# A change to a kernel

A Trainium2 kernel in raw Bass. Each change is traced through the code before it is run; then its result is given, and at the end why.

## The inputs

From the reference program:

~~~python
D_MODEL = 2048
BATCH = 1
SEQ = 256
DEPTH = 2
CHUNK = 64
N_MIXERS = 2
Q_BLOCK = 128
MLA_HEADS = 16
QK_NOPE = 128
QK_ROPE = 64
V_HEAD = 128
Q_LORA = 512
KV_LORA = 512
ROPE_THETA = 10000.0
MLA_QK = QK_NOPE + QK_ROPE
MLA_WIDTH = MLA_HEADS * V_HEAD
MLA_IN = Q_LORA + KV_LORA + QK_ROPE + MLA_WIDTH
ML_HEADS = 8
ML_QK = 128
ML_V = 256
ML_QK_WIDTH = ML_HEADS * ML_QK
ML_WIDTH = ML_HEADS * ML_V
CONV_W = 4
ML_IN = 2 * ML_QK_WIDTH + 2 * ML_WIDTH + 2 * ML_HEADS + ML_WIDTH
ALPHA = (2 * DEPTH) ** 0.25
BETA = (8 * DEPTH) ** -0.25
EPS = 1e-6
DEPTH_2 = 1
HEAD_DIM = 128
N_HEADS_A = D_MODEL // 256
N_KV_A = max(1, N_HEADS_A // 4)
N_HEADS_B = D_MODEL // 256
GRID_W = 64
NA_ROWS = 8
NA_COLS = 16
ROPE_AXIS_DIM = HEAD_DIM // 2
D_FF = -(-(8 * D_MODEL) // (3 * 256)) * 256
NORM_EPS = 1e-6
D_IN = sum(IN_SPLITS)
_drawn_inputs = setup_inputs
def setup_inputs(seed=0):
    out = dict(first_inputs(seed))
    for name, value in second_inputs(seed + 1).items():
        if name != "x":
            out[name + "_2"] = value
    return out
def setup_inputs(seed=0):
    import zlib
    import numpy as np
    out = dict(_drawn_inputs(seed))
    spreads = {}
    factors = {'mla_q_norm': 8.0,
     'mla_kv_norm': 8.0,
     'ml_conv_b': 8.0,
     'ml_head_norm': 8.0,
     'b_ada_2': 3.21,
     'norm1_w_2': 8.0,
     'q_norm_w_2': 8.0,
     'k_norm_w_2': 8.0,
     'nat_rpb_2': 8.0,
     'norm2_w_2': 3.644}
    for name, (base, spread) in spreads.items():
        noise = np.random.default_rng([zlib.crc32(name.encode()), seed]).standard_normal(out[name].shape)
        drawn = base * np.exp(spread * noise) if base else spread * noise
        out[name] = __import__('jax').numpy.asarray(drawn.astype(out[name].dtype))
    for name, factor in factors.items():
        out[name] = (out[name] * factor).astype(out[name].dtype)
    return out
~~~

## The kernel

This version passes the check below. Parts that the changes do not touch are left out, as marked.

~~~python
from contextlib import ExitStack
import concourse.bass as bass
from concourse import mybir
import numpy as np
ALU = mybir.AluOpType
ACT = mybir.ActivationFunctionType
AX_X = mybir.AxisListType.X
F32 = mybir.dt.float32
F32R = mybir.dt.float32r
I32 = mybir.dt.int32
P = 128
SEQ = 256
TOK = SEQ // P
D = 2048
KD = D // P
COLS = 1024
HALF = 512
RING = 4
# ... lines 19 to 27 left out
GRID_W, NA_COLS, REL_R, REL_C = 64, 16, 6, 31
PAD_ROWS = GRID_W - NA_COLS
HD_SCALE = float(HD) ** -0.5
# ... lines 31 to 36 stand in the diff
    PACK[_name] = (sum(n for _, n in PACK.values()), _n)
N_PACK = sum(n for _, n in PACK.values())
CONST = {}
# ... lines 40 to 59 left out
B_MERGE = B_VB + 16
B_WO = B_MERGE + 96
B_FFN = B_WO + 32
B_DOWN = B_FFN + 16 * FFN_PASSES
TURN_PLAN = (
    "c:dve kr@0:act krt@0:act krT@0:act z1@1:act cT@0:split8 qr@1:act qn0@0:act qn1@1:act qrT@0:dve kn0@1:dve "
    "kn1@0:act v0@1:act v1@0:act z0@1:act mo0@1:dve mo1@0:dve "
# ... lines 67 to 73 stand in the diff
LAST_IN_GROUP = {}
FREED = {}
SPLIT_BASE = {}
# ... lines 77 to 85 left out
    SPLIT_BASE[_name] = _total[_kind]
    _total[_kind] += int(_who[len(_kind):] or 1)
    FREED[_name] = (_kind, _total[_kind])
LAST_BLOCK = {"c": B_Z, "z1": B_QR, "qr": B_QN, "qn0": B_QN + 4, "qn1": B_KN, "kn0": B_KN + 4, "kn1": B_V,
              "v0": B_V + 4, "v1": B_Z0, "z0": B_MO, "mo0": B_MO + 16, "mo1": B_CONV, "mlq": B_CONV + 16,
              "mlk": B_VOZ, "lo0": B_LO + 16, "lo1": B_QA, "qa": B_KVA, "kva": B_QB, "qb": B_KB, "kb": B_VB,
              "vb": B_MERGE, "wo0": B_WO + 16, "wo1": B_FFN, "down0": B_DOWN + KF, "down1": B_DOWN + 2 * KF}
for _n, _name in enumerate(("mv0", "mv1", "mo_0", "mo_1", "mz0", "mz1")):
    LAST_BLOCK[_name] = B_VOZ + 16 * (_n + 1)
for _name, _end in (("ga0", 16), ("ga1", 32), ("gb0", 48), ("gb1", 64), ("oa0", 72), ("ob0", 80), ("oa1", 88),
                    ("ob1", 96)):
    LAST_BLOCK[_name] = B_MERGE + _end
# ... lines 98 to 112 stand in the diff
for _slot in range(48):
    _q, _r = divmod(_slot, 16)
    if (_q < 2 and _r in (12, 13)) or (_q > 0 and _r in (0, 1)):
# ... lines 116 to 132 left out
ADA_FIRST = {}
for _name, _n in ADA_BESIDE.items():
    ADA_FIRST[_name] = sum(ADA_BESIDE[_m] for _m in ADA_FIRST)
N_UNITS = sum(ADA_BESIDE.values()) // KD
def two_block_kernel(nc, positions, x, xT, pack, const, gate_b, qk_norm, rpbT, mla_w_in, mla_w_qb, mla_w_kvb,
# ... lines 138 to 141 left out
    with ExitStack() as ctx:
        def at(name, kb, shape, dt=F32):
            return nc.alloc_sbuf_tensor_at(name, shape, dt, offset=BASE + int(kb * K))
# ... lines 145 to 149 left out
        XH = at("XH", 48, [P, KD, SEQ], F32R)
        XL = at("XL", 64, [P, KD, SEQ], F32R)
        X = at("X", 80, [P, TOK, D])
        ada_raw = at("ada_raw", 96, [P, RING, HALF])
# ... lines 154 to 200 left out
        kva_tok = at("kva_tok", 176, [P, TOK, 4, HD])
        kaT = at("kaT", 180, [P, N_KV, SEQ])
        na_bias = at("na_bias", 182, [P, GRID_W, N_A, REL_R])
# ... lines 204 to 209 stand in the diff
        regrouped = [at(f"regrouped{p}", 160 + 4 * p if p < FFN_PASSES - 1 else 200, [P, COLS])
                     for p in range(FFN_PASSES)]
        product_rows = nc.dram_tensor("product_rows", [FFN_PASSES, P, COLS], F32, kind="Internal").ap()
# ... lines 213 to 216 left out
        tmp = at("tmp", 200, [P, COLS])
# ... lines 218 to 265 left out
        ps = ctx.enter_context(nc.psum_tensor("ps", [P, 8 * HALF], F32))
# ... lines 267 to 271 left out
        tile_split = sem("tile_split")
# ... lines 273 to 275 left out
        rows_moved = sem("rows_moved")
        freed_sem = {"act": sem("act_freed"), "dve": sem("dve_freed"), "split": tile_split, "taps": taps_done,
                     "product": product_done}
        ada_landed = [sem(f"ada_landed{i}") for i in range(RING)]
        ada_used = sem("ada_used")
# ... lines 281 to 284 left out
        def ev(name):
            if name not in events:
                events[name] = sem("e_" + name)
            return events[name]
# ... lines 289 to 303 left out
        def col(name, k):
            o = PACK[name][0] + k
# ... lines 306 to 311 stand in the diff
            return ev("three_quarters"), THREES.index(name) + 1
        def complete(name):
            if name in BANKS_BEFORE:
                return tiles_turned, BANKS_BEFORE[name] + 4
            return (block_done, LAST_BLOCK[name]) if name in LAST_BLOCK else (turn_done, TURN_COUNT[name])
        def grp(name):
            return GROUP[name] * 4 * HALF
# ... lines 319 to 327 left out
        def acc_part(u):
            vec, part = u // 4, (u % 4) * HALF
            if vec in (2, 5):
                return acc_g[:, part:part + HALF], 1 if vec == 2 else 3
            return acc_s[:, vec % 3, part:part + HALF], 0 if vec < 2 else 2
        flat = "p a b -> p (a b)"
        COPIES = {"ada1a": P, "ada1": P // 2, "ada2": P // 2}
        def columns(name, n):
            o = grp(name) + KD * n * COPIES[name]
            return ps[:, o:o + KD * COPIES[name]].rearrange("p (k c) -> p k c", k=KD)[:, :, 0]
        x_starts = (0, 2, 4, 8, 12, KD)
# ... lines 339 to 347 stand in the diff
        @block.sync
        def _(sp):
            def rows(w, k):
                return w[bass.ds(k * P, P), :] if not isinstance(k, int) else w[k * P:(k + 1) * P, :]
            def stream(n0, nb, source):
                first = 0
                if n0 == 0:
                    for j in range(RING):
                        dst, src = source(j, j)
                        if j == 0:
                            sp.dma_start(dst[:, HALF:COLS], src[:, HALF:COLS]).then_inc(w_landed[j], 16)
                        else:
                            sp.dma_start(dst, src).then_inc(w_landed[j], 16)
# ... lines 361 to 363 left out
                    for j in range(RING, nb):
                        if j % RING == 0:
                            load_x(j // RING + 1)
                        dst, src = source(j, j % RING)
                        sp.wait_ge(lo_ready, j - RING + 1)
                        sp.dma_start(dst, src).then_inc(w_landed[j % RING], 16)
                    return
                with sp.Fori(first, nb // RING) as g:
                    for j in range(RING):
                        dst, src = source(RING * g + j, j)
                        sp.wait_ge(lo_ready, n0 + RING * g + j - RING + 1)
                        sp.dma_start(dst, src).then_inc(w_landed[j], 16)
# ... lines 376 to 401 left out
            def load(name, dst, src):
                sp.dma_start(dst, src).then_inc(ev(name), 16)
# ... lines 404 to 406 left out
            def blocks(n0, nb, w, c0, beside):
# ... lines 408 to 431 left out
            def second_constants(b):
                if b == 14:
                    sp.wait_ge(tile_split, SPLIT_BASE["yTb"] + 8)
# ... lines 435 to 479 left out
            for c in range(2):
                for q in range(c, 2):
                    cols_ = slice(q * COLS + c * HALF, q * COLS + (c + 1) * HALF)
                    sp.wait_ge(ev(f"result{q}"), 2 + c - q)
                    sp.dma_start(out[0, P:2 * P, cols_], X[:, 1, cols_]).then_inc(ev("stored"), 16)
            sp.wait_ge(ev("stored"), 96)
        @block.gpsimd
        def _(pool):
            def load(name, dst, src):
                pool.dma_start(dst, src).then_inc(ev(name), 16)
# ... lines 490 to 494 left out
            def ada_units(u0, u1):
                def four(u, g, wait):
                    for j in range(RING):
                        if wait:
                            pool.wait_ge(ada_used, 16 * u + (RING * g + (j - RING + 1)))
                        pool.dma_start(ada_raw[:, j, :],
                                       w_ada[0][bass.ds((RING * g + j) * P, P), bass.ds(u * HALF, HALF)]) \
                            .then_inc(ada_landed[j], 16)
                if u0 == 0:
                    four(0, 0, False)
                    with pool.Fori(1, KD // RING) as g:
                        four(0, g, True)
                    u0 = 1
# ... lines 508 to 513 stand in the diff
                pool.wait_ge(acc_zero, zeroed)
                pool.dma_start(acc[0:1, :], b_ada[0:1, b0:b0 + n]).then_inc(bias_landed, 16)
            pool.wait_ge(block_done, 2)
# ... lines 517 to 535 left out
            pool.wait_ge(*complete("gates"))
# ... lines 537 to 546 left out
            ada_units(10, 12)
            pool.wait_ge(*complete("ada1"))
            pool.wait_ge(tile_split, SPLIT_BASE["hTa"] + 5)
            init_acc(acc_s[:, :, :].rearrange(flat), 3 * D, 2 * D, 20)
            pool.wait_ge(ev("padded"), 96)
            for qc in range(GRID_W):
# ... lines 553 to 583 stand in the diff
            def link(ins):
                own[0] += 1
                ins.then_inc(s_act, 1)
                act.wait_ge(s_act, own[0])
            def hi_block(n, j, count):
# ... lines 589 to 591 left out
                nc.scalar.copy(hi[:, j, :], raw[:, j, :]).then_inc(hi_ready, 1)
            def first4(n0):
                for j in range(RING):
                    hi_block(n0 + j, j, landed(n0 + j, j))
            def first3(n0):
                for j in range(RING - 1):
                    hi_block(n0 + j, j, landed(n0 + j, j))
            def fourth(n0):
                hi_block(n0 + 3, 3, landed(n0 + 3, 3))
# ... lines 601 to 605 left out
            def rest_blocks(n0, b0, b1, before=lambda b: None):
                for b in range(b0, b1):
                    before(b)
                    hi_block(n0 + b, b % RING, landed(n0 + b, b % RING))
            def turn(name):
                act.wait_ge(*complete(name))
                return grp(name)
            def bank_turned(name, n):
                act.wait_ge(tiles_turned, BANKS_BEFORE[name] + n + 1)
# ... lines 615 to 631 left out
            def operand_part(names, part, event, gain, shift, after_second=lambda: None, after_fourth=lambda: None):
                name = names[part]
                g = grp(name)
                for k in range(8):
# ... lines 636 to 642 left out
                    if kk >= 4 and kk % 2 == 0:
                        act.wait_ge(tile_split, SPLIT_BASE[names[0]] + kk // 2)
# ... lines 645 to 660 left out
            def x_hi(q):
                act.wait_ge(ev(f"xT{q}"), 16)
                nc.scalar.copy(XH[:, x_part(q), :], xT_raw[:, x_part(q), :]).then_inc(ev("x_hi"), 1)
# ... lines 664 to 666 left out
            nc.scalar.copy(hi[:, 0, 0:HALF], raw[:, 0, 0:HALF]).then_inc(ev("hi0_half"), 1)
            act.wait_ge(w_landed[0], 16)
            nc.scalar.copy(hi[:, 0, HALF:COLS], raw[:, 0, HALF:COLS]).then_inc(hi_ready, 1)
# ... lines 670 to 673 left out
            def inputs_before(b):
                if b % RING == 0:
                    x_hi(b // RING + 1)
                if b == 15:
                    act.wait_ge(ev("small1"), 16)
                    nc.scalar.copy(small_parts[:, :, 0, :], small_raw[:, :, :]).then_inc(ev("small_hi"), 1)
# ... lines 680 to 692 left out
            def key_rope_before(b):
                if b == 9:
                    act.wait_ge(*complete("kr"))
                    nc.scalar.copy(krf[:, :], ps[:, grp("kr"):grp("kr") + SEQ]).then_inc(freed_sem["act"], 1)
# ... lines 697 to 722 left out
            act.wait_ge(*complete("qrT"))
# ... lines 724 to 737 left out
            def mla_copy(h):
# ... lines 739 to 741 left out
                nc.scalar.copy(probT[:, :], ps[:, mla_turned:mla_turned + 3 * P]).then_inc(A1["copied"], 1)
            def mla_hi(h):
                act.wait_ge(A1["backed"], h + 1)
                nc.scalar.copy(YH[:, mla_head(h), :], ps[:, mla_back:mla_back + SEQ]).then_inc(A1["hi"], 1)
# ... lines 746 to 748 left out
            for k in range(24):
# ... lines 750 to 753 left out
                if k == 7:
                    act.wait_ge(*half_of("z0"))
                    nc.scalar.copy(z_tok[:, 0, 0:COLS], T("z0", 0)).then_inc(ev("z0_freed0"), 1)
                if k == 8:
                    act.wait_ge(*complete("z0"))
                    nc.scalar.copy(z_tok[:, 1, 0:COLS], T("z0", 1)).then_inc(freed_sem["act"], 1)
# ... lines 760 to 789 left out
            nc.scalar.copy(mods[:, 0, :], columns("ada1a", 0)).then_inc(freed_sem["act"], 1)
# ... lines 791 to 813 left out
            nc.scalar.copy(small_parts[:, :, 0, :], small_raw[:, :, :]).then_inc(ev("small_hi"), 1)
# ... lines 815 to 855 left out
            for name, k0, b0, b1 in (("yTa", 0, 3, 9), ("yTb", 8, 9, 16)):
                for k in range(0 if k0 else 2, 8):
# ... lines 858 to 860 left out
                    nc.scalar.mul(XH[:, k0 + k, :], ps[:, o:o + SEQ], col("head_norm", k0 + k)).then_inc(M2["hi"], 1)
# ... lines 862 to 875 left out
            def row_copy(q):
                cols_ = slice(q * COLS, (q + 1) * COLS)
                nc.scalar.copy(X[:, 0, cols_], ps[:, row0_at(q):row0_at(q) + COLS]).then_inc(ev("row_copied"), 1)
# ... lines 879 to 888 left out
            for q in range(2):
                cols_ = slice(q * COLS, (q + 1) * COLS)
# ... lines 891 to 928 left out
            def blk_exps(p):
# ... lines 930 to 943 left out
                if p >= 2:
# ... lines 945 to 947 left out
                    nc.scalar.copy(H[:, hh, :], ps[:, value_slot:value_slot + SEQ]).then_inc(A3["hi"], 1)
            def gate_half(name, tok, dst):
                if tok == 0:
                    act.wait_ge(*half_of(name))
                    nc.scalar.copy(dst[:, 0, :], T(name, 0)).then_inc(ev(name + "_freed0"), 1)
                else:
                    act.wait_ge(*complete(name))
                    nc.scalar.copy(dst[:, 1, :], T(name, 1)).then_inc(freed_sem["act"], 1)
            for slot in range(48):
# ... lines 957 to 965 left out
                if slot in (38, 40, 42, 44):
                    q, tok = divmod((slot - 38) // 2, 2)
                    act.wait_ge(ev(("ga0", "ga1")[q] + "_freed0"), 1)
                    act.wait_ge(freed_sem["act"], FREED[("ga0", "ga1")[q]][1])
# ... lines 970 to 972 left out
            each_tok("gb0", lambda t: sig_b[0][:, t, :], ACT.Sigmoid)
            rest(B_MERGE + 48, 16)
            first4(B_MERGE + 64)
            each_tok("gb1", lambda t: sig_b[1][:, t, :], ACT.Sigmoid)
            rest(B_MERGE + 64, 8)
# ... lines 978 to 996 stand in the diff
            scratch = lambda t, q: h_norm[:, t, q * COLS:(q + 1) * COLS]
            sqrt_table()
            half_squares(1, "x3", scratch, (0,))
# ... lines 1000 to 1002 left out
            half_squares(1, "x3", scratch, (1,))
# ... lines 1004 to 1006 left out
            act.wait_ge(freed_sem["dve"], FREED["ada2"][1])
            operand_part(("h2Ta", "h2Tb"), 0, "h2_full", *modulated)
# ... lines 1009 to 1019 stand in the diff
            operand_part(("h2Ta", "h2Tb"), 1, "h2_full", *modulated)
            rest_blocks(B_FFN, 8, 16)
            for p in range(FFN_PASSES):
# ... lines 1023 to 1038 left out
            def result(tok, cols_):
                nc.scalar.mul(X[:, tok, cols_], X[:, tok, cols_], ry[:, tok:tok + 1]).then_inc(ev("result0"), 1)
# ... lines 1041 to 1057 left out
        def _(dve):
# ... lines 1059 to 1067 left out
            def lo_block(n, j):
                dve.wait_ge(hi_ready, n + 1)
                nc.vector.tensor_tensor(lo[:, j, :], raw[:, j, :], hi[:, j, :].bitcast(F32), ALU.subtract) \
                  .then_inc(lo_ready, 1)
            def ada_block(u, k):
# ... lines 1073 to 1076 left out
                else:
                    dve.wait_ge(ada_used, m)
                dve.wait_ge(ada_landed[m % RING], 16 * (m // RING + 1))
                nc.vector.scalar_tensor_tensor(out=acc, in0=ada_raw[:, m % RING, :], scalar=c_act[:, k:k + 1], in1=acc,
                                               op0=ALU.mult, op1=ALU.add).then_inc(ada_used, 1)
            def first4(n0):
                for j in range(RING):
                    lo_block(n0 + j, j)
            def first3(n0):
                for j in range(RING - 1):
                    lo_block(n0 + j, j)
# ... lines 1088 to 1094 left out
            def rest_blocks(n0, b0, b1, nb, name=None, hooks=(), before=lambda b: None, beside=None):
                name, start = beside or (name, 0)
                nb -= start
                count = ADA_BESIDE.get(name, 0)
                for b in range(b0, b1):
                    before(b)
                    lo_block(n0 + b, b % RING)
                    done = b - start - RING
                    for m in range(count * done // (nb - RING), count * (done + 1) // (nb - RING)):
                        ada_block((ADA_FIRST[name] + m) // KD, (ADA_FIRST[name] + m) % KD)
                    if done < len(hooks):
                        hooks[done]()
# ... lines 1107 to 1112 stand in the diff
            def rsqrt(n, scale, src, event=None, at=0):
                a, y, t = ra[:, at:at + n], ry[:, at:at + n], rt[:, at:at + n]
                if n == 1:
# ... lines 1116 to 1207 left out
            def split_operand(part, event, n0, first_lo=False):
                for k, n in ((0, 1), (1, 1), (2, 2), (4, 2), (6, 2)) if part == 0 else ((k, 2) for k in range(8, 16, 2)):
# ... lines 1210 to 1215 left out
                    nc.vector.tensor_tensor(l, src, h.bitcast(F32), ALU.subtract).then_inc(tile_split, 1)
# ... lines 1217 to 1219 left out
            def x_lo(q):
                dve.wait_ge(ev("x_hi"), q + 1)
                nc.vector.tensor_tensor(XL[:, x_part(q), :], xT_raw[:, x_part(q), :],
                                        XH[:, x_part(q), :].bitcast(F32), ALU.subtract).then_inc(ev("x_lo"), 1)
            x_lo(0)
            dve.wait_ge(ev("hi0_half"), 1)
            nc.vector.tensor_tensor(lo[:, 0, 0:HALF], raw[:, 0, 0:HALF], hi[:, 0, 0:HALF].bitcast(F32),
                                    ALU.subtract).then_inc(ev("lo0_half"), 1)
            dve.wait_ge(hi_ready, 1)
            nc.vector.tensor_tensor(lo[:, 0, HALF:COLS], raw[:, 0, HALF:COLS], hi[:, 0, HALF:COLS].bitcast(F32),
                                    ALU.subtract).then_inc(lo_ready, 1)
# ... lines 1231 to 1268 left out
            def key_lo():
                dve.wait_ge(ev("small_hi"), 1)
                nc.vector.tensor_tensor(small_parts[:, :, 1, :], small_raw[:, :, :],
                                        small_parts[:, :, 0, :].bitcast(F32), ALU.subtract).then_inc(ev("small_lo"), 1)
# ... lines 1273 to 1303 left out
            dve.wait_ge(tiles_turned, BANKS_BEFORE["cT"] + 1)
# ... lines 1305 to 1587 left out
            def split_y(name, k0, ks):
                for k in ks:
# ... lines 1590 to 1594 left out
                    nc.vector.scalar_tensor_tensor(out=XL[:, k0 + k, :], in0=ps[:, o:o + SEQ],
                                                   scalar=col("head_norm", k0 + k),
                                                   in1=XH[:, k0 + k, :].bitcast(F32), op0=ALU.mult, op1=ALU.subtract) \
                      .then_inc(tile_split, 1)
            dve.wait_ge(tiles_turned, BANKS_BEFORE["yTa"] + 1)
# ... lines 1600 to 1632 left out
            def normalise_second(halves):
                for half in halves:
                    cols_ = slice(half * COLS, (half + 1) * COLS)
# ... lines 1636 to 1645 left out
            def x2_rows(tok):
                for q in range(2):
                    cols_ = slice(q * COLS, (q + 1) * COLS)
# ... lines 1649 to 1708 left out
            def wait_tables():
                dve.wait_ge(ev("tables2"), 64)
                dve.wait_ge(freed_sem["act"], FREED["qa"][1])
# ... lines 1712 to 1753 left out
            def blk_lo(h):
                H, L, hh = blk_head(h)
                dve.wait_ge(A3["hi"], h + 1)
                nc.vector.tensor_tensor(L[:, hh, :], ps[:, value_slot:value_slot + SEQ],
                                        H[:, hh, :].bitcast(F32), ALU.subtract).then_inc(A3["lo"], 1)
# ... lines 1759 to 1779 left out
            def merge_columns(name, q, first_done):
                for tok in range(TOK):
                    if tok == 0:
                        dve.wait_ge(*first_done)
                    else:
                        dve.wait_ge(freed_sem["dve"], FREED[name][1])
# ... lines 1786 to 1798 stand in the diff
                    first4(n0)
                    turn(name)
                q = n // 2
                sig = (sig_a, sig_b)[n % 2]
                dve.wait_ge(*((freed_sem["act"], FREED["gb" + str(q)][1]) if n % 2 else (ev("gate_a"), 2 * q + 2)))
                for tok in range(TOK):
# ... lines 1805 to 1811 stand in the diff
                    if tok == 0 and n == 3:
                        ins.then_inc(ev("ob1_first"), 1)
                    elif tok == 0:
                        first_tok = mark(ins)
# ... lines 1816 to 1830 stand in the diff
                if tok == 0:
                    link(ins)
# ... lines 1833 to 1835 left out
                nc.vector.tensor_tensor(xs, xs, tmp[:, :], ALU.add).then_inc(ev(event), 1)
                dve.wait_ge(ev(event), 2 * q + tok + 1)
            def gated_residual(name, q, row, event):
# ... lines 1839 to 1845 stand in the diff
            rest(B_WO + 16, 16, "wo1")
            dve.wait_ge(*half_of("wo1"))
            gated_token("wo1", 1, 0, g_row, "x3")
            rms_token(0, 5, None)
            turn("wo1")
            gated_token("wo1", 1, 1, g_row, "x3")
# ... lines 1852 to 1858 left out
            def ffn_product(p):
                up = gate_up(grp(f"ffn{p}"))[:, :, 1, :]
                t = tmp[:, :].rearrange("p (t n) -> p t n", t=TOK)
# ... lines 1862 to 1872 stand in the diff
                                        regrouped[p][:, :].rearrange("p (a f s) -> p a f s", a=4, s=32),
                                        by_quarter(FH, p).bitcast(F32), ALU.subtract).then_inc(product_split, 1)
# ... lines 1875 to 1877 left out
            for p in range(FFN_PASSES):
# ... lines 1879 to 1903 left out
            def last_quarter(c):
                dve.wait_ge(*(complete("down1") if c else three_of("down1")))
                cols_ = slice(COLS + c * HALF, COLS + (c + 1) * HALF)
# ... lines 1907 to 1909 left out
                nc.vector.tensor_tensor(X[:, 1, cols_], X[:, 1, cols_], t, ALU.add).then_inc(ev("x4"), 1)
# ... lines 1911 to 1919 left out
            for c in range(2):
                cols_ = slice(COLS + c * HALF, COLS + (c + 1) * HALF)
# ... lines 1922 to 1925 left out
        def _(pe):
            mm = nc.tensor.matmul
            def start(name):
                if LAST_IN_GROUP[name] is not None:
                    kind, n = FREED[LAST_IN_GROUP[name]]
                    pe.wait_ge(freed_sem[kind], n)
# ... lines 1932 to 1944 left out
            def token_major(name, n0, nb, H, L, need=None, width=COLS, per_block=1, blocks=None,
                            then=lambda b: None, half_done=False, first_free=None, second_free=None):
                b0, b1 = blocks or (0, nb)
                g = start(name) if b0 == 0 and first_free is None else grp(name)
                if first_free is not None:
                    pe.wait_ge(*first_free)
                for b in range(b0, b1 - RING if half_done else b1):
                    pe.wait_ge(lo_ready, n0 + b + 1)
                    for sub in range(per_block):
                        if need is not None:
                            pe.wait_ge(*need(b * per_block + sub))
                        for tok in range(TOK):
                            if first_free is not None and b == 0 and tok == 1:
                                start(name)
                                if second_free is not None:
                                    pe.wait_ge(*second_free)
                            ins = token_part(g, nb * per_block, H, L, b, tok, per_block, sub)
                    ins.then_inc(block_done, 1)
                    then(b)
                if half_done:
                    for b in range(b1 - RING, b1):
                        pe.wait_ge(lo_ready, n0 + b + 1)
                        if need is not None:
                            pe.wait_ge(*need(b))
                        ins = token_part(g, nb, H, L, b, 0)
                    ins.then_inc(ev("first_half"), 1)
                    if half_done == "quarters":
                        for b in range(b1 - RING, b1):
                            ins = token_part(g, nb, H, L, b, 1, cs=(0,))
                        ins.then_inc(ev("three_quarters"), 1)
                    for b in range(b1 - RING, b1):
                        token_part(g, nb, H, L, b, 1, cs=(1,) if half_done == "quarters" else None) \
                            .then_inc(block_done, 1)
# ... lines 1978 to 2020 left out
            def transposes(name, tiles, waits={}):
                g = start(name)
                for n, (o, src) in enumerate(tiles):
                    if n in waits:
                        pe.wait_ge(*waits[n])
                    ins = nc.tensor.transpose(ps[0:src.shape[1], g + o:g + o + P], src, ident[:, :])
                    if name in BANKS_BEFORE and n % 4 == 3:
                        ins.then_inc(tiles_turned, 1)
                if name not in BANKS_BEFORE:
                    done(ins)
# ... lines 2031 to 2042 left out
            def operand_tiles(src, k0):
                return [(k * SEQ + tok * P, src[:, tok, (k0 + k) * P:(k0 + k + 1) * P])
                        for k in range(8) for tok in range(TOK)]
# ... lines 2046 to 2067 left out
            token_major("c", B_C, 16, XH, XL, lambda k: (ev("x_lo"), k // 2 + 1 if k < 4 else k // 4 + 2),
                        blocks=(2, 16))
# ... lines 2070 to 2084 left out
            transposes("cT", operand_tiles(c_tok, 0))
# ... lines 2086 to 2096 left out
            def mla_scores(h):
# ... lines 2098 to 2103 left out
                for blk, (o, nk) in enumerate(MLA_UNITS):
                    t = slice(blk * P, (blk + 1) * P)
                    dst = ps[:, mla_score + o:mla_score + o + nk]
# ... lines 2107 to 2208 left out
            x1_tiles = chunks_ready("x1Ta")
# ... lines 2210 to 2212 left out
            transposes("x1Tb", operand_tiles(X, 8))
# ... lines 2214 to 2264 left out
            token_major("mz1", B_VOZ + 80, 16, XH, XL, then=lambda b: heads_after(16 + b),
                        first_free=(ev("mz0_first"), 1))
            pe.wait_ge(M2["w"], ML_H)
            pe.wait_ge(M2["y"], 8)
            y_tiles = lambda k: (tile_split, SPLIT_BASE["yTa"] + k + 1)
            transposes("yTa", operand_tiles(oz, 0)[:8])
            token_major("lo0", B_LO, 16, XH, XL, y_tiles, blocks=(0, 1), first_free=(ev("mz1_first"), 1))
            transposes("yTa", operand_tiles(oz, 0)[8:], {0: (M2["h"], 15), 4: (M2["h"], 16)})
            token_major("lo0", B_LO, 16, XH, XL, y_tiles, blocks=(1, 7))
            pe.wait_ge(M2["y"], 16)
            transposes("yTb", operand_tiles(oz, 8))
            token_major("lo0", B_LO, 16, XH, XL, y_tiles, blocks=(7, 16))
            token_major("lo1", B_LO + 16, 16, XH, XL, half_done=True)
            def ada_row(name, units):
                g = start(name)
                pe.wait_ge(ada_used, 16 * units)
# ... lines 2281 to 2308 left out
            h_tiles = chunks_ready("hTa")
            token_major("qa", B_QA, 16, XH, XL, h_tiles, blocks=(0, 5), first_free=(ev("row_copied"), 1),
                        second_free=(ev("row_copied"), 2))
            pe.wait_ge(ev("h_norm0"), 2)
            pe.wait_ge(ev("h_norm1_rest"), 1)
            transposes("hTb", operand_tiles(h_norm, 8))
            token_major("qa", B_QA, 16, XH, XL, h_tiles, blocks=(5, 16))
# ... lines 2316 to 2330 left out
            def blk_head_step(p):
                if p == 0:
                    pe.wait_ge(freed_sem["act"], FREED["vb"][1])
# ... lines 2334 to 2394 left out
            pe.wait_ge(A3["lo"], 2 * N_A)
            token_major("gb1", B_MERGE + 48, 16, XH, XL)
# ... lines 2397 to 2409 stand in the diff
            start("h2Ta")
            turn_first("h2Ta", h_norm, h2_ready, [(k, t) for k in range(8) for t in range(TOK)])
            h2_tiles = chunks_ready("h2Ta")
            token_major("ffn0", B_FFN, 16, XH, XL, h2_tiles, blocks=(0, 5))
            pe.wait_ge(ev("h_norm0"), 4)
            pe.wait_ge(ev("h_norm1"), 3)
            transposes("h2Tb", operand_tiles(h_norm, 8))
# ... lines 2417 to 2445 left out
def kernel(**inputs):
# ... lines 2447 to 2473 left out
    for n, (shape, dtype) in enumerate(_OUTS):
        aps.append(nc.dram_tensor(f"out_{n}_dram", shape, mybir.dt.from_np(np.dtype(dtype)),
                                  kind="ExternalOutput").ap())
# ... lines 2477 to 2479 left out
~~~

## The check

Each version is built for the chip and then run in the instruction-level simulator with its race detector on. The run must end, and the outputs must be finite and agree with the reference within bounds. A version can fail by a data race, a semaphore race, a deadlock, NaN or inf, wrong values, a read of memory that it has not written, or a refusal by the build. The simulator fills memory that was never written with NaN and refuses most reads of bytes that still belong to an earlier tile.

## Change 1, to the kernel above

~~~diff
--- before.py
+++ after.py
@@ -31,6 +31,7 @@
 D_FF = 5632
 KF = D_FF // P
 FFN_PASSES = D_FF // HALF
+REGROUPED = ("m0", "m1a", "m1b",) + tuple(f"ffn{_p}" for _p in range(FFN_PASSES))
 PACK = {}
 for _name, _n in (("q_norm", 4), ("kv_norm", 4), ("ln_w0", 16), ("ln_b0", 16), ("head_norm", 16), ("conv_w", 64),
                   ("conv_b", 16), ("norm1", 16), ("norm2", 16), ("c", 16)):
@@ -67,7 +68,7 @@
     "ada1a@1:act x1Ta@1:split5 mlq@0:taps8 x1Tb:split4 mlk@1:taps8 mv0:act gates:dve mv1@1:act mo_0:act mo_1:act mz0:act mz1@0:act "
     "yTa:split8 lo0:dve yTb:split8 lo1@1:dve "
     "ada1@0:dve hTa@0:split5 qa@1:act hTb@0:split4 kva@0:act qb:act kb:act g1@0:act qaT@0:act kaT@0:act vb@1:act "
-    "ga0@0:act ga1@0:act gb0@0:act gb1:act oa0:dve ob0:dve oa1:dve ob1:dve mTa:split4 wo0:dve mTb:split4 wo1@0:dve "
+    "ga0@0:act ga1@0:act gb0@0:act gb1:act oa0:dve ob0:dve oa1:dve ob1:dve wo0:dve wo1@0:dve "
     "ada2@1:dve h2Ta:split5 ffn0:product1 h2Tb@0:split4 ffn1@0:product1").split() \
     + [f"ffn{i}:product1" for i in range(2, FFN_PASSES)] + ["down0:dve", "g2:act", "down1@1:dve"]
 GROUP = {}
@@ -98,15 +99,15 @@
 for _p in range(FFN_PASSES):
     LAST_BLOCK[f"ffn{_p}"] = B_FFN + 16 * (_p + 1)
 BANKS_BEFORE = {_name: 4 * _n for _n, _name in enumerate(
-    ("cT", "x1Ta", "x1Tb", "yTa", "yTb", "hTa", "hTb", "mTa", "mTb", "h2Ta", "h2Tb"))}
+    ("cT", "x1Ta", "x1Tb", "yTa", "yTb", "hTa", "hTb", "h2Ta", "h2Tb"))}
 TURN_COUNT = {}
 for _name in GROUP:
     if _name not in LAST_BLOCK and _name not in BANKS_BEFORE:
         TURN_COUNT[_name] = len(TURN_COUNT) + 1
 ADA_BESIDE = {"z1": 16, "kv": 12, "z0": 16, "mo0": 16, "mo1": 14, "mlq": 0, "mlk": 4, "mv0": 16, "mv1": 20, "mo_0": 20,
               "mo_1": 20, "mz0": 6, "mz1": 6, "lo0": 8, "lo1": 10,
-              "qa": 8, "kb": 12, "vb": 16, "ga0": 12, "ga1": 12, "gb0": 12, "gb1": 16, "oa0": 6, "ob0": 6, "oa1": 6,
-              "ob1": 6, "wo0": 12, "wo1": 12}
+              "qa": 8, "kb": 12, "vb": 16, "ga0": 12, "ga1": 12, "gb0": 12, "gb1": 16, "oa0": 7, "ob0": 8, "oa1": 5,
+              "ob1": 2, "wo0": 13, "wo1": 13}
 for _p in range(1, 9):
     ADA_BESIDE[f"ffn{_p}"] = 8
 CASTS = {}
@@ -204,6 +205,16 @@
         prob2 = at("prob2", 194, [P, 4, SEQ])
         probT2 = at("probT2", 198, [P, 2, SEQ])
         merged = sig_a
+        merged_turned = (at("merged_turned0", 72, [P, 2 * COLS]), at("merged_turned1", 144, [P, 2 * COLS]))
+        merged_regrouped = (at("merged_regrouped0", 56, [P, 2 * COLS]), at("merged_regrouped1", 128, [P, 2 * COLS]))
+        merged_rows = nc.dram_tensor("merged_rows", [2, P, 2 * COLS], F32, kind="Internal").ap()
+        MERGED = {"m0": (0, 8), "m1a": (8, 4), "m1b": (12, 4)}
+        def merged_part(ms, name):
+            k, n = MERGED[name]
+            return ms[k // 8][:, k % 8 * SEQ:(k % 8 + n) * SEQ]
+        def operand_part_of(m, name):
+            k, n = MERGED[name]
+            return by_quarter(m, k // n, n)
         FH = at("FH", 112, [P, KF, SEQ], F32R)
         FL = at("FL", 156, [P, KF, SEQ], F32R)
         squares_turned = at("squares_turned", 156, [P, FFN_PASSES, COLS])
@@ -306,6 +317,10 @@
             return pk[:, o:o + 1]
         HALVES = ("z0", "mo1", "lo1", "ga0", "ga1", "ob1", "wo1", "down1")
         THREES = ("mo1", "down1")
+        def squares_of(name):
+            return ev("squares_turned"), REGROUPED.index(name) + 1
+        def rows_of(name):
+            return rows_moved, 80 * (REGROUPED.index(name) + 1)
         def half_of(name):
             return ev("first_half"), HALVES.index(name) + 1
         def three_of(name):
@@ -339,9 +354,11 @@
         X_PARTS = len(x_starts) - 1
         def x_part(q):
             return slice(x_starts[q], x_starts[q + 1])
-        def by_quarter(m, p):
-            return m[:, 4 * p:4 * p + 4, :].rearrange("p f (t a e) -> p a f t e", t=TOK, a=4) \
+        def by_quarter(m, p, n=4):
+            return m[:, n * p:n * p + n, :].rearrange("p f (t a e) -> p a f t e", t=TOK, a=4) \
                 .rearrange("p a f t e -> p a (f t) e")
+        def quarters(m):
+            return m.rearrange("p (a f s) -> p a f s", a=4, s=32)
         def gate_up(g):
             return ps[:, g:g + 4 * HALF].rearrange("p (t c n) -> p t c n", t=TOK, c=2)
         block = ctx.enter_context(nc.Block())
@@ -508,6 +525,27 @@
                 with pool.Fori(u0, u1) as u:
                     with pool.Fori(0, KD // RING) as g:
                         four(u, g, True)
+                ada_sent[0] = 16 * u1
+            ada_sent = [0]
+            def ada_to(m1):
+                for m in range(ada_sent[0], min(m1, 16 * N_UNITS)):
+                    u, k = divmod(m, KD)
+                    if m >= RING:
+                        pool.wait_ge(ada_used, m - RING + 1)
+                    pool.dma_start(ada_raw[:, m % RING, :], w_ada[0][k * P:(k + 1) * P, u * HALF:(u + 1) * HALF]) \
+                        .then_inc(ada_landed[m % RING], 16)
+                    ada_sent[0] = m + 1
+            def regroup(name, dst, src, scratch):
+                n = src.shape[1] // 4
+                pool.wait_ge(*squares_of(name))
+                if REGROUPED.index(name):
+                    pool.wait_ge(rows_moved, 80 * REGROUPED.index(name))
+                pool.dma_start(scratch, src).then_inc(rows_moved, 16)
+                pool.wait_ge(rows_moved, 80 * REGROUPED.index(name) + 16)
+                for c in range(4):
+                    part = scratch.rearrange("(a i) n -> i a n", a=4)[:, :, c * n:(c + 1) * n]
+                    pool.dma_start(dst[32 * c:32 * c + 32, :].rearrange("p (a n) -> p a n", a=4), part) \
+                        .then_inc(rows_moved, 16)
             def init_acc(acc, b0, n, zeroed):
                 for o in range(0, n, HALF):
                     nc.gpsimd.memset(acc[:, o:o + HALF], 0.0).then_inc(acc_zero, 1)
@@ -553,31 +591,20 @@
                 src = bass.AP(padded.tensor, padded.offset + (GRID_W - 1 - qc) * row,
                               [[(2 * GRID_W - 1) * row, 2], [1, GRID_W * row]])
                 load("bias", na_bias[qc::GRID_W, :, :, :].rearrange("p c h i -> p (c h i)"), src)
-            ada_units(12, 20)
-            pool.wait_ge(*complete("mTa"))
+            ada_units(12, 17)
+            for name in MERGED:
+                if name != "m1b":
+                    ada_to(ADA_FIRST["ob1" if name == "m0" else "wo0"] + RING)
+                regroup(name, merged_part(merged_regrouped, name), merged_part(merged_turned, name),
+                        merged_part((merged_rows[0], merged_rows[1]), name))
+            ada_to(16 * 20)
             init_acc(acc_g[:, :], 5 * D, D, 24)
-            ada_sent = [16 * 20]
-            def ada_to(m1):
-                for m in range(ada_sent[0], min(m1, 16 * N_UNITS)):
-                    u, k = divmod(m, KD)
-                    pool.wait_ge(ada_used, m - RING + 1)
-                    pool.dma_start(ada_raw[:, m % RING, :], w_ada[0][k * P:(k + 1) * P, u * HALF:(u + 1) * HALF]) \
-                        .then_inc(ada_landed[m % RING], 16)
-                    ada_sent[0] = m + 1
-            def regroup(p):
-                pool.wait_ge(ev("ffn_turned"), p + 1)
-                pool.dma_start(product_rows[p], squares_turned[:, p, :]).then_inc(rows_moved, 16)
-                pool.wait_ge(rows_moved, 80 * p + 16)
-                for c in range(4):
-                    src = product_rows[p].rearrange("(a i) n -> i a n", a=4)[:, :, c * SEQ:(c + 1) * SEQ]
-                    pool.dma_start(regrouped[p][32 * c:32 * c + 32, :].rearrange("p (a n) -> p a n", a=4), src) \
-                        .then_inc(rows_moved, 16)
             for p in range(FFN_PASSES):
                 ada_to(ADA_FIRST[f"ffn{p + 1}"] + RING if p < 8 else 16 * N_UNITS)
                 if p == FFN_PASSES - 1:
                     pool.wait_ge(*complete("ffn10"))
                     load("final_row", *bcast(final_row[:, :], final_w))
-                regroup(p)
+                regroup(f"ffn{p}", regrouped[p], squares_turned[:, p, :], product_rows[p])
         @block.scalar
         def _(act):
             own = [0]
@@ -978,19 +1005,18 @@
             for n in range(3):
                 first4(B_MERGE + 72 + 8 * n)
                 rest(B_MERGE + 72 + 8 * n, 8)
-            first3(B_WO)
-            for name in ("mTa", "mTb"):
-                g = grp(name)
-                for k in range(4):
-                    k0 = (8 if name == "mTb" else 0) + 2 * k
-                    bank_turned(name, k)
-                    nc.scalar.copy(XH[:, k0:k0 + 2, :].rearrange(flat), ps[:, g + k * HALF:g + (k + 1) * HALF]) \
-                      .then_inc(ev("m_hi"), 1)
-                    if name == "mTa" and k == 0:
-                        fourth(B_WO)
-                if name == "mTa":
-                    rest_blocks(B_WO, 4, 8)
-            rest_blocks(B_WO, 8, 16)
+            def merged_hi(name):
+                act.wait_ge(*rows_of(name))
+                if name == "m1a":
+                    act.wait_ge(ev("m_split"), 1)
+                nc.scalar.copy(operand_part_of(XH, name), quarters(merged_part(merged_regrouped, name)))                   .then_inc(ev("m_hi"), 1)
+            merged_hi("m0")
+            first4(B_WO)
+            rest_blocks(B_WO, 4, 8)
+            merged_hi("m1a")
+            rest_blocks(B_WO, 8, 10)
+            merged_hi("m1b")
+            rest_blocks(B_WO, 10, 16)
             first4(B_WO + 16)
             half_squares(0, "x3", lambda t, q: h_norm[:, t, q * COLS:(q + 1) * COLS])
             rest(B_WO + 16, 16)
@@ -1009,11 +1035,11 @@
             def ffn_silu(p):
                 g = turn(f"ffn{p}")
                 if p:
-                    act.wait_ge(ev("ffn_turned"), p)
+                    act.wait_ge(*squares_of(f"ffn{p - 1}"))
                 nc.scalar.activation(tmp[:, :].rearrange("p (t n) -> p t n", t=TOK), gate_up(g)[:, :, 0, :],
                                      ACT.Silu).then_inc(ev("ffn_silu"), 1)
             def ffn_hi(p):
-                act.wait_ge(rows_moved, 80 * (p + 1))
+                act.wait_ge(*rows_of(f"ffn{p}"))
                 nc.scalar.copy(by_quarter(FH, p), regrouped[p][:, :].rearrange("p (a f s) -> p a f s", a=4, s=32)) \
                   .then_inc(ev("ffn_hi"), 1)
             rest_blocks(B_FFN, 4, 8)
@@ -1107,6 +1133,13 @@
             def turn(name):
                 dve.wait_ge(*complete(name))
                 return grp(name)
+            def turn_squares(dst, src, f):
+                n = f * TOK * 32
+                for c in range(4):
+                    ins = nc.vector.transpose(
+                        dst[:, c * n:(c + 1) * n].rearrange("p (f t e) -> p f t e", f=f, t=TOK),
+                        src.rearrange("p t (f c e) -> p c f t e", c=4, e=32)[:, c])
+                ins.then_inc(ev("squares_turned"), 1)
             def free(ins):
                 ins.then_inc(freed_sem["dve"], 1)
             rms_done = [0]
@@ -1786,13 +1819,14 @@
                     m = merged[q][:, tok, :]
                     nc.vector.tensor_tensor(m, m, sig_b[q][:, tok, :], ALU.add) \
                       .then_inc(ev("merged"), 1)
-            def split_merged(name, k):
-                g = grp(name)
-                k0 = (8 if name == "mTb" else 0) + 2 * k
-                dve.wait_ge(ev("m_hi"), k0 // 2 + 1)
-                nc.vector.tensor_tensor(XL[:, k0:k0 + 2, :].rearrange(flat), ps[:, g + k * HALF:g + (k + 1) * HALF],
-                                        XH[:, k0:k0 + 2, :].rearrange(flat).bitcast(F32), ALU.subtract) \
-                  .then_inc(tile_split, 1)
+            def split_merged(name, n):
+                dve.wait_ge(ev("m_hi"), n)
+                nc.vector.tensor_tensor(operand_part_of(XL, name), quarters(merged_part(merged_regrouped, name)),
+                                        operand_part_of(XH, name).bitcast(F32), ALU.subtract)                   .then_inc(ev("m_split"), 1)
+            def turn_merged(name):
+                k, n = MERGED[name]
+                cols_ = slice(k % 8 * P, (k % 8 + n) * P)
+                turn_squares(merged_part(merged_turned, name), merged[k // 8][:, :, cols_], n)
             for n, name in enumerate(("oa0", "ob0", "oa1", "ob1")):
                 n0 = B_MERGE + 72 + 8 * n
                 if n < 3:
@@ -1805,7 +1839,6 @@
                     if n == 3:
                         if tok:
                             first3(n0)
-                            split_merged("mTa", 0)
                         dve.wait_ge(*(complete(name) if tok else half_of("ob1")))
                     v = sig[q][:, tok, :]
                     ins = nc.vector.tensor_tensor(v, v, T(name, tok), ALU.mult)
@@ -1816,15 +1849,20 @@
                 free(ins)
                 if n == 1:
                     merge_columns(name, q, (s_dve, first_tok))
+                if n == 2:
+                    dve.wait_ge(ev("merged"), 2)
+                    turn_merged("m0")
                 if n < 3:
                     rest(n0, 8, ("ob0", "oa1", "ob1")[n])
-            for name in ("mTa", "mTb"):
-                for k in range(1 if name == "mTa" else 0, 4):
-                    split_merged(name, k)
-                if name == "mTa":
-                    lo_block(B_WO + 3, 3)
-                    merge_columns("ob1", 1, (ev("ob1_first"), 1))
-                    rest_blocks(B_WO, 4, 8, 16, "wo0")
+                if n == 2:
+                    split_merged("m0", 1)
+            merge_columns("ob1", 1, (ev("ob1_first"), 1))
+            dve.wait_ge(ev("merged"), 4)
+            turn_merged("m1a")
+            lo_block(B_WO + 3, 3)
+            turn_merged("m1b")
+            rest_blocks(B_WO, 4, 8, 16, "wo0")
+            split_merged("m1a", 2)
             def gated_token(name, q, tok, row, event):
                 xs = X[:, tok, q * COLS:(q + 1) * COLS]
                 ins = nc.vector.tensor_tensor(tmp[:, :], T(name, tok), row[:, q * COLS:(q + 1) * COLS], ALU.mult)
@@ -1839,7 +1877,9 @@
                 turn(name)
                 for tok in range(TOK):
                     gated_token(name, q, tok, row, event)
-            rest_blocks(B_WO, 8, 16, 16, "wo0")
+            rest_blocks(B_WO, 8, 10, 16, "wo0")
+            split_merged("m1b", 3)
+            rest_blocks(B_WO, 10, 16, 16, "wo0")
             first4(B_WO + 16)
             dve.wait_ge(freed_sem["act"], FREED["g1"][1])
             gated_residual("wo0", 0, g_row, "x3")
@@ -1862,11 +1902,7 @@
                 dve.wait_ge(ev("ffn_silu"), p + 1)
                 nc.vector.tensor_tensor(t, t, up, ALU.mult).then_inc(product_done, 1)
                 dve.wait_ge(product_done, p + 1)
-                for c in range(4):
-                    src = tmp[:, :].rearrange("p (t f c e) -> p c f t e", t=TOK, c=4, e=32)[:, c]
-                    ins = nc.vector.transpose(squares_turned[:, p, c * SEQ:(c + 1) * SEQ]
-                                              .rearrange("p (f t e) -> p f t e", f=4, t=TOK), src)
-                ins.then_inc(ev("ffn_turned"), 1)
+                turn_squares(squares_turned[:, p, :], t, 4)
             def ffn_lo(p):
                 dve.wait_ge(ev("ffn_hi"), p + 1)
                 nc.vector.tensor_tensor(by_quarter(FL, p),
@@ -2397,13 +2433,8 @@
             for n, name in enumerate(("oa0", "ob0", "oa1", "ob1")):
                 token_major(name, B_MERGE + 64 + 8 * n, 8, *((yaH, yaL) if n % 2 == 0 else (ybH, ybL)),
                             half_done=n == 3)
-            pe.wait_ge(ev("merged"), 2)
-            transposes("mTa", operand_tiles(merged[0], 0))
-            m_tiles = lambda k: (tile_split, SPLIT_BASE["mTa"] + k // 2 + 1)
-            token_major("wo0", B_WO, 16, XH, XL, m_tiles, blocks=(0, 5), first_free=(ev("ob1_first"), 1))
-            pe.wait_ge(ev("merged"), 4)
-            transposes("mTb", operand_tiles(merged[1], 0))
-            token_major("wo0", B_WO, 16, XH, XL, m_tiles, blocks=(5, 16))
+            token_major("wo0", B_WO, 16, XH, XL, lambda k: (ev("m_split"), max(k // 4, 1)),
+                        first_free=(ev("ob1_first"), 1))
             token_major("wo1", B_WO + 16, 16, XH, XL, half_done=True)
             h2_ready = [(ev("h_norm0"), 3), (ev("h_norm1"), 2)]
             ada_columns("ada2", (0, 1), 20)
~~~

### Trace

1. The hunks in diff order.
- `REGROUPED` lists m0, m1a, m1b, ffn0 to ffn10.
- `TURN_PLAN` and `BANKS_BEFORE` lose mTa and mTb; `ADA_BESIDE` is redistributed.
- New SBUF `merged_turned` (72, 144) and `merged_regrouped` (56, 128), DRAM `merged_rows`, and slicing helpers.
- `squares_of`, `rows_of`, `by_quarter(n)` and `quarters`.
- Pool: `ada_to` and `regroup` are generalised; `ada_units(12, 17)`; the wait on `complete("mTa")` goes.
- Act: `merged_hi` three times; the ffn waits are renamed.
- DVE: `turn_squares`, `turn_merged`, and `split_merged` on `m_split`.
- PE: merged transposes are removed; wo0 needs `m_split`.

2. Data movement. For m0, `turn_squares` has f=8, n=512. Its block transpose puts feature c·32+e of chunk f, token t·128+32a+i, at partition 32a+e, column c·512+(f,t,i). `regroup` reads rows `(a i)` and writes partition 32c+e, columns (a, f, t, i). `quarters` views these as a=4, f·t=16, s=32, and `by_quarter(XH, 0, 8)` places them at chunk f, column t·128+32a+i. That is the matmul layout. For m1a, k=8, n=4: `by_quarter(XH, 2, 4)` is chunks 8:12 and columns 0:1024 of buffer 1. For m1b, index 3 gives 12:16 and columns 1024:2048. The ffn call has f=4, n=256, the former pattern. Shapes agree.

3. Do the new low buffers collide with XH and XL? XH spans 48–64 KiB, XL 64–80. `merged_regrouped0` is 56–64 (chunks 8–15 of XH) and `merged_turned0` is 72–80 (chunks 8–15 of XL). The last earlier PE reader shown is gb1. DVE turns m0 at n=2 after `turn("oa1")`, and PE matmuls complete in program order, so gb1 is finished. m0's copy writes XH 48–56 and reads 56–64, so they are disjoint. m1a's copy writes 56–60, under `act.wait_ge(ev("m_split"), 1)`, after DVE read regrouped0. m1a's split writes XL 72–76; the DMA that read turned0 finished before `rows_of("m0")`, hence before `m_hi`. Ordered.

4. The high buffers: 144–152 is written after `merged` reaches 4, so all ob1 matmuls and both additions are finished; 128–136 is written later still. The attention operands may overlap them safely. The address of `sig_a`, which holds `merged[1]`, is left out; nothing printed shows an overlap.

5. Who fills `merged` before it is transposed? `dve.wait_ge(ev("merged"), 2)` precedes m0 and the wait for 4 precedes m1a and m1b. These close the same-engine read-after-write, which the Trainium skill's VectorE page says a DRAIN alone does not make safe. The semaphore on the last of four transposes covers the earlier ones on the strict FIFO.

6. Counts on `rows_moved`: m0 waits for 16, issues four DMAs, reaches 80. m1a waits for 80, then 96, ending at 160; m1b ends at 240; ffn0 waits for 240, 256, ends at 320, which is `rows_of("ffn0")`; ffn10, index 13, ends at 1120. Can a later DMA fill an earlier wait? The new wait for 80·index before each first DMA excludes it. `squares_turned` gets 1 to 14 in the same order from DVE alone.

7. Ada counts. Up to gb1 the sum is 272 = 16·17, matching `ada_units(12, 17)`, which leaves `ada_sent` at 272. Then oa0 279, ob0 287, oa1 292, ob1 294, wo0 307, wo1 320: the total needed at unit 20. Before m0 the pool sends m up to 295, last waiting for `ada_used` 292, which DVE reaches before ob1's rest. Blocks 292 and 293 are already sent. Before m1a it sends up to 297, waiting for 294; wo0's blocks 4 to 7 use 294 to 297. Block 8 needs 298, sent after m1b's regroup, which waits on nothing later in DVE. No cycle. Over wo0's twelve trips, the last runs from 13·11//12=11 to 13: two blocks.

8. Act against DVE. Act finishes ob1's hi blocks, then `merged_hi("m0")`. DVE turned m0 before ob1's rest and waits for `m_hi` 1 after it. Act's `first4(B_WO)` gives DVE its three blocks; the fourth may wait for ob1's end, which PE can reach. PE blocks 0–7 need `m_split` 1, 8–11 need 2, 12–15 need 3. m1a's hi comes after act block 7, which cannot depend on more than early PE blocks. m1b's split precedes DVE block 10. All progress.

9. PSUM groups. The group parser is left out. The first-half waits of mz1 and lo0 suggest that an unmarked name alternates. Then ob1 is in 1, and removing mTa moves wo0 to 0, beside `wo1@0`. Does `first_free=(ev("ob1_first"), 1)` still protect wo0? In group 0 the earlier tenant is oa1, whose DVE reads precede `ob1_first`; `start("wo0")` also waits for its release at token 1. If instead wo0 kept group 1, `ob1_first` and ob1's release cover it. wo1 in group 0 waits in `start` for wo0's release; DVE reaches `gated_residual("wo0")` after `first4(B_WO + 16)`, before wo1's rest, so this costs time only. ada2 in group 1 then waits on ob1's release, and DVE counts are unchanged because mTa and mTb were split-kind.

10. Removed waits. Pool formerly waited for mTa before `init_acc(acc_g...)`. Now it follows `squares_turned` 3, which follows ob1's completion on PE and therefore the earlier g1 reading of `acc_g`; it also waits for `ada_used` 316. `tiles_turned` and `tile_split` bases drop with the removed work. DVE splits move to `m_split`. The remaining `tmp` protection, `squares_of(f"ffn{p - 1}")`, names the transposes of the previous pass.

11. Operand legality: the transposes are SBUF to SBUF in 32×32 blocks with three free dimensions, as in the ffn form; the f·t merge in `by_quarter` is uniform (256 = 2·128). DMAs touch only SBUF and DRAM, with contiguous 512- or 256-element runs. One more semaphore net is small.

12. No fault follows from the printed lines. The riskiest access is the m1a copy into XH over regrouped0, closed by `act.wait_ge(ev("m_split"), 1)`. The residue is the unseen placement of `sig_a` and the group parser. The forecast is a pass.

Verdict before the run: it passes the check (chance of passing: 80 in 100).

### Result

The version passed the check. It also gave the right result on a Trainium2 chip.

## Why change 1 passed

A near version failed with a semaphore race:

~~~text
SemaphoreRace: Activation (I-5188) waits for semaphore $113 rows_moved >= 80, which can be met by Pool (I-2893) (incremented it to 16), Pool (I-2895) (incremented it to 32), Pool (I-2896) (incremented it to 48), Pool (I-2897) (incremented it to 64), Pool (I-2898) (incremented it to 80) and also by Pool (I-2893) (incremented it to 16), Pool (I-2896) (incremented it to 48), Pool (I-2897) (incremented it to 64), Pool (I-2898) (incremented it to 80), Pool (I-2900) (incremented it to 96): on hardware the wait may pass after either.
~~~

From that version to this one (the hunks that bear on the fault; 9 others are left out):

~~~diff
--- before.py
+++ after.py
@@ -533,4 +539,6 @@
                 n = src.shape[1] // 4
                 pool.wait_ge(*squares_of(name))
+                if REGROUPED.index(name):
+                    pool.wait_ge(rows_moved, 80 * REGROUPED.index(name))
                 pool.dma_start(scratch, src).then_inc(rows_moved, 16)
                 pool.wait_ge(rows_moved, 80 * REGROUPED.index(name) + 16)
@@ -1854,18 +1852,16 @@
                 if n == 2:
                     dve.wait_ge(ev("merged"), 2)
-                    turn_merged(0)
-                    turn_merged(1)
+                    turn_merged("m0")
                 if n < 3:
                     rest(n0, 8, ("ob0", "oa1", "ob1")[n])
                 if n == 2:
-                    split_merged(0)
-                    split_merged(1)
+                    split_merged("m0", 1)
             merge_columns("ob1", 1, (ev("ob1_first"), 1))
             dve.wait_ge(ev("merged"), 4)
-            turn_merged(2)
+            turn_merged("m1a")
             lo_block(B_WO + 3, 3)
-            turn_merged(3)
+            turn_merged("m1b")
             rest_blocks(B_WO, 4, 8, 16, "wo0")
-            split_merged(2)
+            split_merged("m1a", 2)
             def gated_token(name, q, tok, row, event):
                 xs = X[:, tok, q * COLS:(q + 1) * COLS]
~~~

The likeliest break was the shared count `rows_moved`. Each `regroup` issues one DMA into DRAM and, after that lands, four more, for 80 in all. The next name's first DMA increments the same semaphore. Here `pool.wait_ge(rows_moved, 80 * REGROUPED.index(name))` keeps it back until all earlier increments have arrived.

The near version lacked that line, and turned its parts 0 and 1 back to back with `turn_merged(0)` and `turn_merged(1)`. Its message gives two sets that reach 80: I-2893, I-2895, I-2896, I-2897, I-2898, or the same with I-2900 in place of I-2895. Likely I-2900 is part 1's first DMA, and the wait is Activation's for part 0. Activation could then copy `merged_regrouped` before one quarter landed.

The deciding rule is in the message. The Trainium skill's DMA page supports it for the chip: when two DMAs in flight share a semaphore, the later one's engine completions can fill the earlier one's count. The original ffn `regroup` had no such wait; likely `ev("ffn_turned")` came late enough through lines left out.

The other reuse risk, m1a's copy into XH over `merged_regrouped0`, is held by `act.wait_ge(ev("m_split"), 1)`; removing that line was not run.

The trace in hindsight. Step 6 decided it: it asked whether a later DMA could fill an earlier wait and closed it with the wait for 80·index. Step 12 instead ranked the XH copy as riskiest; the near run points to `rows_moved`. Step 11 is false in "with contiguous 512- or 256-element runs": that holds for the four gathers, while the first DMA of each merged `regroup` moves rows of 2048 or 1024 elements. The recounted sums 272, 294, 307, 320 and the end at 1120 stand. Step 4 rested on the left-out address of `sig_a`, and step 9 guessed the left-out group parser. The pass settles that neither makes this version fail, not which group wo0 takes.

To carry over. When a change adds more multi-DMA transfers to one shared semaphore, and a consumer waits for less than the total, check that the first DMA of each transfer is issued only after all increments of the one before are known to have arrived (here by a wait for the full count), or is ordered after the consumer's wait, because its increments can otherwise satisfy a consumer's earlier wait.
